# A change to a kernel

A Trainium2 kernel in raw Bass. Each change is traced through the code before it is run; then its result is given, and at the end why.

## The inputs

From the reference program:

~~~python
D_MODEL = 1024
BATCH = 1
SEQ = 512
DEPTH = 1
DEC_BATCH = 8
DEC_SEQ = 8
PAST_LEN = 512
PAGE_SIZE = 128
NSA_HEADS = 8
NSA_KV_HEADS = 2
NSA_GROUP = NSA_HEADS // NSA_KV_HEADS
HEAD_DIM = 64
CMP_LEN = 32
CMP_STRIDE = 16
CMP_HIDDEN = 4 * HEAD_DIM
SEL_BLOCK = 64
SEL_TOP = 16
WINDOW = 512
WIN_Q_BLOCK = 128
SEL_Q_BLOCK = 64
DN_HEADS = 8
DN_HEAD_DIM = 64
CONV_W = 4
DN_CHUNK = 64
NUM_BUCKETS = 32
MAX_DISTANCE = 128
N_GROUPS = 4
EXPERTS_PER_GROUP = 8
N_EXPERTS = N_GROUPS * EXPERTS_PER_GROUP
TOP_K_IN_GROUP = 2
D_EXPERT = D_MODEL // 4
EPS = 1e-6
NEG_INF = -1e30
F32 = jnp.float32
NSA_Q_DIM = NSA_HEADS * HEAD_DIM
NSA_KV_DIM = NSA_KV_HEADS * HEAD_DIM
DN_DIM = DN_HEADS * DN_HEAD_DIM
DN_CONV_DIM = 3 * DN_DIM
MIX_WIDTH = NSA_Q_DIM + DN_DIM
IN_SPLITS = (NSA_Q_DIM, NSA_KV_DIM, NSA_KV_DIM, NSA_KV_DIM, NSA_KV_DIM, NSA_KV_DIM, NSA_KV_DIM,
             3 * NSA_HEADS, DN_CONV_DIM, DN_HEADS, DN_HEADS, DN_DIM)
IN_DIM = sum(IN_SPLITS)
~~~

The reference program's inputs, by name, type and shape:

~~~text
x_prompt: float32 [1, 512, 1024]
x_sample: float32 [8, 8, 1024]
cache_cmp_k: float32 [1, 40, 128, 2, 64]
cache_cmp_v: float32 [1, 40, 128, 2, 64]
cache_sel_k: float32 [1, 40, 128, 2, 64]
cache_sel_v: float32 [1, 40, 128, 2, 64]
cache_win_k: float32 [1, 8, 512, 2, 64]
cache_win_v: float32 [1, 8, 512, 2, 64]
state_delta: float32 [1, 8, 8, 64, 64]
state_conv: float32 [1, 8, 3, 1536]
page_table: int32 [8, 4]
c_prompt: float32 [1, 1024]
c_sample: float32 [8, 1024]
rel_bias: float32 [32, 8]
w_ada: float32 [1, 1024, 6144]
b_ada: float32 [1, 6144]
norm_mix_g: float32 [1, 1024]
norm_ffn_g: float32 [1, 1024]
w_in: float32 [1, 1024, 3368]
cmp_pos_k: float32 [1, 32, 64]
cmp_w1_k: float32 [1, 2048, 256]
cmp_w2_k: float32 [1, 256, 64]
cmp_pos_v: float32 [1, 32, 64]
cmp_w1_v: float32 [1, 2048, 256]
cmp_w2_v: float32 [1, 256, 64]
conv_w: float32 [1, 4, 1536]
dn_a_log: float32 [1, 8]
dn_dt_bias: float32 [1, 8]
dn_norm_g: float32 [1, 64]
w_out: float32 [1, 1024, 1024]
router_group_w: float32 [1, 1024, 4]
router_group_b: float32 [1, 4]
router_expert_w: float32 [1, 1024, 32]
router_expert_b: float32 [1, 32]
expert_w_gate: float32 [1, 32, 1024, 256]
expert_w_up: float32 [1, 32, 1024, 256]
expert_w_down: float32 [1, 32, 256, 1024]
final_norm_g: float32 [1024]
~~~

## The kernel

This version passes the check below. Parts that the changes do not touch are left out, as marked.

~~~python
from contextlib import ExitStack
import math
import numpy as np
import concourse.bass as bass
from concourse import mybir
F32 = mybir.dt.float32
I32 = mybir.dt.int32
ALU = mybir.AluOpType
ACT = mybir.ActivationFunctionType
AX = mybir.AxisListType.X
P = 128
D = 1024
KD = D // P
# ... lines 14 to 16 left out
NTOK = SEQ + NB * TS
TILES = 5
# ... lines 19 to 38 left out
NE = 32
NG = 4
EPG = NE // NG
DE = D // 4
# ... lines 43 to 51 left out
NSEQ = NB + 1
RB_C = 519
# ... lines 54 to 58 left out
    half = BUCKETS // 2
    edges, last = [], -1
# ... lines 61 to 69 left out
    def __init__(self, eng, sem):
        self.eng, self.sem, self.n = eng, sem, 0
# ... lines 72 to 78 left out
    PS = m.PS
    c_in, const, ada_in, bada_in, rb_in = sem("c_in"), sem("const"), [sem(f"ada_in{i}") for i in range(4)], sem("bada_in"), sem("rb_in")
    ident_ok, silu_ok, cT_ps, cT_ok = sem("ident_ok"), sem("silu_ok"), sem("cT_ps"), sem("cT_ok")
# ... lines 82 to 186 left out
def stage_projection(nc, m, sb, sem, t, outs):
    PS = m.PS
    x_in, h_ok, hT_ps, hT_ok = [sem(f"x_in{i}") for i in range(TILES)], sem("h_ok"), sem("hT_ps"), sem("hT_ok")
    mod_in, masks, zeroed = sem("mod_in"), sem("masks"), sem("zeroed")
    w_in = [sem(f"w_in{i}") for i in range(3)]
# ... lines 192 to 204 left out
    own = ["v" if n % 2 else "a" for n in range(len(units))]
    before = lambda n, e: sum(o == e for o in own[:n + 1])
    with ExitStack() as ctx:
        wring = ctx.enter_context(nc.sbuf_tensor("wring", [P, 3, KD, ZB], F32))
        ssq = ctx.enter_context(nc.sbuf_tensor("ssq", [P, 3, TILES], F32))
# ... lines 210 to 212 left out
        mod = ctx.enter_context(nc.sbuf_tensor("mod01", [P, 2, 2, D], F32))
        zero = m.mixT[0:T, :, :].rearrange("p c n -> p (c n)")[:, 0:D]
        convw = ctx.enter_context(nc.sbuf_tensor("convw", [CW, CONVD], F32))
        block = ctx.enter_context(nc.Block())
        def evacuate(eng, n, copy, done):
# ... lines 218 to 228 left out
            else:
                r = ROWS[i]
                o = (0, ZA // 2, ZA)[g]
                src = PS[0:r, b, 0:w] if w <= 512 else PS[0:r, b:b + 2, 0:w // 2]
# ... lines 233 to 257 left out
        def _(pool):
            link = Chain(pool, masks)
            link(nc.gpsimd.memset(zero, 0.0))
            for i, c in enumerate((HD, TS)):
# ... lines 262 to 264 left out
                link(nc.gpsimd.affine_select(out=u, in_=u, compare_op=ALU.is_ge, fill=0.0, base=0,
                                             pattern=[[-c, nb], [0, c]], channel_multiplier=1))
                link(nc.gpsimd.affine_select(out=u, in_=u, compare_op=ALU.is_ge, fill=0.0, base=c - 1,
                                             pattern=[[c, nb], [0, c]], channel_multiplier=-1))
# ... lines 269 to 275 left out
            for l in range(6):
# ... lines 277 to 279 left out
                u = m.level[:, l, :].rearrange("p (b s j) -> p b s j", s=2, j=w)
                link(nc.gpsimd.affine_select(out=u, in_=u, compare_op=ALU.is_ge, fill=0.0, base=-w,
                                             pattern=[[-2 * w, nb], [-P, 2], [0, w]], channel_multiplier=1))
                link(nc.gpsimd.affine_select(out=u, in_=u, compare_op=ALU.is_ge, fill=0.0, base=2 * w - 1,
                                             pattern=[[2 * w, nb], [0, 2], [0, w]], channel_multiplier=-1))
            pool.wait_ge(z_ps, 1)
            xs = m.xs_dram.ap().rearrange("(j p) d -> j p d", p=T)
            for j in range(NT):
                pool.dma_start(xs[j], zero).then_inc(zeroed, 16)
            pool.wait_ge(zeroed, 16 * NT)
        @block.scalar
        def _(act):
            for i in range(PT):
                act.dma_start(x[:, i, :], t["x_prompt"][0, i * P:(i + 1) * P, :]).then_inc(x_in[i], 16)
            act.dma_start(x[0:NB * TS, PT, :], t["x_sample"].rearrange("b j d -> (b j) d")).then_inc(x_in[PT], 16)
            for i in range(TILES):
                r = ROWS[i]
                act.wait_ge(x_in[i], 16)
                nc.scalar.activation(PS[0:r, 6:8, :].rearrange("p b n -> p (b n)"), x[0:r, i, :], ACT.Square, accum_out=ssq[0:r, 0, i:i + 1]).then_inc(sq, 1)
                act.wait_ge(sq, i + 1)
                nc.scalar.activation(ssq[0:r, 1, i:i + 1], ssq[0:r, 0, i:i + 1], ACT.Sqrt, scale=1.0 / D, bias=m.eps[0:r, 0:1]).then_inc(rt, 1)
# ... lines 301 to 372 left out
def stage_conv(nc, m, sb, sem, t, outs):
    PS = m.PS
    conv_ok, silu_ok, sq_ok, rt_ok, sel_ok, selT_ps, selT_ok = [sem("c_" + x) for x in ("conv_ok", "silu_ok", "sq_ok", "rt_ok", "sel_ok", "selT_ps", "selT_ok")]
    inv_ok, inv_ps, y_ok, kv_ps, kv_a, kv_v = [sem("c_" + x) for x in ("inv_ok", "inv_ps", "y_ok", "kv_ps", "kv_a", "kv_v")]
# ... lines 377 to 381 left out
    QK = 2 * DNH * HD // P
    N = XW - CW + 1
    nh = NSEQ * (CW - 1)
    NR = 32 + DNH
# ... lines 386 to 523 left out
def stage_delta(nc, m, sb, sem, t, outs):
    PS = m.PS
# ... lines 526 to 533 left out
    LEVELS = [6] * PT + [3]
    M4 = DNH // 2
    R = NB * TS
    assert M4 <= PT and NB * R <= 512
    C2 = 2 * PT
    before = lambda i: sum(LEVELS[:i])
    scans = lambda i: min(2 * i, C2 + 1)
    with ExitStack() as ctx:
        def tb(name, shape):
            return ctx.enter_context(nc.sbuf_tensor(name, shape, F32))
# ... lines 544 to 551 left out
        dm, egb, bt, qk, T, Y, Pm = [tb("w_" + x, wide) for x in ("dm", "egb", "bt", "qk", "T", "Y", "Pm")]
# ... lines 553 to 570 left out
        every = lambda a, n: a.unsqueeze(1).to_broadcast([P, n, P])
# ... lines 572 to 985 left out
    PS = m.PS
    pt_in, raw_in, w_in = sem("c_pt_in"), [sem(f"c_raw_in{s}") for s in range(2)], [sem(f"c_w_in{s}") for s in range(2)]
# ... lines 988 to 991 left out
        def tb(name, shape, dt=F32):
            return ctx.enter_context(nc.sbuf_tensor(name, shape, dt))
        pt = tb("pt", [1, NB * PAGES], I32)
        raw = (m.pages[:, CMP_K], tb("cmp_v_pages", [P, NB * PAGES, P])[:, :, :])
        xT = tb("xT", [P, 2, NSEQ, NPAIR])
# ... lines 997 to 1138 left out
    PS = m.PS
# ... lines 1140 to 1178 left out
def stage_attention(nc, m, sb, sem, t, outs):
    PS = m.PS
    gate_out, gate_in, sg, qs_ok = sem("a_gate_out"), sem("a_gate_in"), sem("a_sg"), sem("a_qs_ok")
# ... lines 1182 to 1187 left out
    for kind, br, a, i in units:
# ... lines 1189 to 1194 left out
    ends = lambda u: units[u][1] == WIN and units[u][0] == "s"
# ... lines 1196 to 1204 left out
    with ExitStack() as ctx:
        def tb(name, shape):
            return ctx.enter_context(nc.sbuf_tensor(name, shape, F32))
        gate = tb("gate", [P, TILES, 24])
        gateS = tb("gateS", [P, NB // 2, 3])
        spare = [m.pages[:, x].rearrange("p j n -> p (j n)") for x in range(2)]
# ... lines 1211 to 1280 left out
        def _(dve):
# ... lines 1282 to 1321 left out
            def normalise(u):
# ... lines 1323 to 1327 left out
                if kind == "p":
# ... lines 1329 to 1331 left out
                    if br == CMP and i == 0:
                        link(ins)
                        ins = V.tensor_scalar(gr[:, u % 2, :], gr[:, u % 2, :], m.seen[:, 0:1], None, ALU.mult)
                    ins.then_inc(gr_ok, 1)
                    dve.wait_ge(gr_ok, u + 1)
                    for g in range(G // 2):
                        row = pr[:, u % 2, g * 512:g * 512 + w]
                        ins = V.tensor_scalar(row, row, gr[:, u % 2, g:g + 1], None, ALU.mult)
# ... lines 1340 to 1344 left out
            def outputs(u):
                kind, br, a, i = units[u]
# ... lines 1347 to 1370 left out
        def _(pe):
            MM = nc.tensor.matmul
            def scores(u):
                kind, br, a, i = units[u]
# ... lines 1375 to 1398 left out
            def turn(u):
                kind, br, a, i = units[u]
                pe.wait_ge(pn_v, u + 1)
                if kind == "p":
                    pe.wait_ge(pn_a, u + 1)
                for n in of("k", u):
                    if n >= 2:
                        pe.wait_ge(pt_a, n - 1)
                    for x, j in enumerate(pieces[n][2]):
                        kw = keys[u][j]
                        if kind == "p":
                            for g in range(G):
                                last = nc.tensor.transpose(PS[0:kw, 4 + n % 2, g * P:(g + 1) * P], pr[:, u % 2, g * 512 + j * P:g * 512 + j * P + kw], m.ident[:, :])
                        else:
                            last = nc.tensor.transpose(PS[0:kw, 4 + n % 2, x * P:(x + 1) * P], pr[:, u % 2, j * P:j * P + kw], m.ident[:, :])
                    last.then_inc(pt_ps, 1)
            def values(u):
                kind, br, a, i = units[u]
# ... lines 1417 to 1438 left out
            def finish(u):
# ... lines 1440 to 1442 left out
                for r in range(2):
                    last = nc.tensor.transpose(PS[:, 4 + n % 2, r * 64:(r + 1) * 64], oS[:, r, :, :].rearrange("p u d -> p (u d)"), m.ident[0:64, 0:64])
                last.then_inc(pt_ps, 1)
            for s in range(len(units) + 2):
                if s < len(units):
                    scores(s)
                if s >= 2 and ends(s - 2):
                    finish(s - 2)
# ... lines 1451 to 1472 stand in the diff
        rw = tb("rw", [P, KD, NG + NE])
        rb = tb("rb", [P, NG + NE])
        ssq = tb("ssq_r", [P, 3, TILES])
# ... lines 1476 to 1484 stand in the diff
        oh8 = tb("oh8", [P, 2, TILES, EPG])
        p12 = tb("p12", [P, 2, TILES])
# ... lines 1487 to 1498 stand in the diff
            for half in range(2):
                sp.dma_start(wo[:, :, half * 512:(half + 1) * 512], t["w_out"][0].rearrange("(c p) n -> p c n", p=P)[:, :, half * 512:(half + 1) * 512]).then_inc(w_in[half], 16)
            for i in range(PT):
# ... lines 1502 to 1521 stand in the diff
                for c in range(TOPK):
                    pool.indirect_dma_start(m.xs_dram.ap(), bass.IndirectOffsetOnAxis(ap=m.pos[0:r, c * TILES + i:c * TILES + i + 1], axis=0),
                                            h2[0:r, i, :], None).then_inc(m.xs_out, 16)
        @block.tensor
        def _(pe):
            MM = nc.tensor.matmul
            for i in range(TILES + 1):
                if i < TILES:
# ... lines 1530 to 1532 left out
                    for half in range(2):
                        if i == 0:
                            pe.wait_ge(w_in[half], 16)
                        for c in range(8):
                            last = MM(PS[0:r, b + half, :], m.mixT[:, c, i * P:i * P + r], wo[:, c, half * 512:(half + 1) * 512], start=(c == 0), stop=(c == 7))
                    last.then_inc(y_ps, 1)
                if i:
                    j = i - 1
                    r = ROWS[j]
                    pe.wait_ge(h_ok, j + 1)
                    if j:
                        pe.wait_ge(hT_ok, j)
                    for k in range(KD):
                        last = nc.tensor.transpose(PS[:, 4 + k // 4, (k % 4) * P:(k % 4) * P + r], h2[0:r, j, k * P:(k + 1) * P], m.ident[0:r, 0:r])
                    last.then_inc(hT_ps, 1)
                    pe.wait_ge(hT_ok, j + 1)
                    if j == 0:
                        pe.wait_ge(r_in, 64)
                    for k in range(KD):
# ... lines 1552 to 1563 stand in the diff
                r = ROWS[i]
                act.wait_ge(x2_ok, i + 1)
                nc.scalar.activation(h2[0:r, i, :], m.x2[0:r, i, :], ACT.Square, accum_out=ssq[0:r, 0, i:i + 1]).then_inc(sq_ok, 1)
                act.wait_ge(sq_ok, i + 1)
                nc.scalar.activation(ssq[0:r, 1, i:i + 1], ssq[0:r, 0, i:i + 1], ACT.Sqrt, scale=1.0 / D, bias=m.eps[0:r, 0:1]).then_inc(rt_ok, 1)
# ... lines 1569 to 1573 left out
        def _(dve):
            V = nc.vector
            link = Chain(dve, chain)
            dve.wait_ge(x_in, 16 * TILES)
            dve.wait_ge(mod_in, 16 * SPREAD_DMAS)
            link(V.memset(lg[:, :, :], 0.0))
            for i in range(TILES):
                r, b, v = ROWS[i], 2 * (i % 2), VAR[i]
                dve.wait_ge(y_ps, i + 1)
                link(V.tensor_tensor(h2[0:r, i, :], PS[0:r, b:b + 2, :].rearrange("p b n -> p (b n)"), mod[0:r, v, 0, :], ALU.mult))
# ... lines 1584 to 1598 stand in the diff
            def first_of(dst, val, top, tmp_, n):
                link(V.tensor_tensor(tmp_, val, bc(top, n), ALU.is_equal))
                link(V.tensor_tensor(tmp_, tmp_, dn(n), ALU.mult))
                link(V.tensor_reduce(s1[:, :], tmp_, AX, ALU.max))
                link(V.tensor_tensor(dst, tmp_, bc(s1[:, :], n), ALU.is_equal))
            link(V.tensor_reduce(wgt[:, :], g4, AX, ALU.max))
            first_of(oh4[:, :, :], g4, wgt[:, :], a4[:, :, :], NG)
            V.tensor_tensor(e4[:, :, :], g4, bc(wgt[:, :], NG), ALU.subtract).then_inc(exp_in, 1)
# ... lines 1607 to 1610 left out
            V.tensor_tensor(pe8[:, :, :], le[:, :, :], bc(s1[:, :], EPG), ALU.subtract).then_inc(exp_in, 1)
# ... lines 1612 to 1618 left out
            for c in range(TOPK):
                link(V.tensor_reduce(p12[:, c, :], pe8[:, :, :], AX, ALU.max))
                first_of(oh8[:, c], pe8[:, :, :], p12[:, c, :], a8[:, :, :], EPG)
                if c == 0:
                    link(V.scalar_tensor_tensor(out=pe8[:, :, :], in0=oh8[:, 0], scalar=-2.0, in1=pe8[:, :, :], op0=ALU.mult, op1=ALU.add))
            link(V.tensor_tensor(s1[:, :], p12[:, 0, :], p12[:, 1, :], ALU.add))
            link(V.reciprocal(s1[:, :], s1[:, :]))
            link(V.tensor_tensor(s1[:, :], s1[:, :], wgt[:, :], ALU.mult))
            for c in range(TOPK):
                link(V.tensor_tensor(m.choice[:, c, :], p12[:, c, :], s1[:, :], ALU.mult))
                link(V.tensor_tensor(E[:, c].rearrange("p i (g e) -> p i g e", g=NG), oh4[:, :, :].unsqueeze(3).to_broadcast([P, TILES, NG, EPG]),
# ... lines 1630 to 1638 stand in the diff
            for s in (1, 2, 4, 8, 16):
                link(V.tensor_copy(ends[:, 1 - a, 0:s], ends[:, a, 0:s]))
# ... lines 1641 to 1653 stand in the diff
            link(V.tensor_scalar(tef[:, :], tef[:, :], float(NE - 1), None, ALU.min))
# ... lines 1655 to 1835 stand in the diff
    with ExitStack() as ctx:
        def tb(name, shape):
            return ctx.enter_context(nc.sbuf_tensor(name, shape, F32))
        mod, fg = m.mod_f, m.fg
        rows = tb("rows", [P, TOPK, 2, D])
        junk = tb("junk_f", [P, D])
        ssq = tb("ssq_f", [P, 3, TILES])
        block = ctx.enter_context(nc.Block())
        @block.sync
        def _(sp):
            for i in range(TILES):
                sp.wait_ge(o_ok, i + 1)
                if i < PT:
                    sp.dma_start(outs[0][0, i * P:(i + 1) * P, :], m.x2[:, i, :]).then_inc(out_done, 16)
                else:
                    sp.dma_start(outs[1].rearrange("b j d -> (b j) d"), m.x2[0:NB * TS, i, :]).then_inc(out_done, 16)
# ... lines 1852 to 1890 left out
def build(nc, ins, outs):
    t = ins
    with ExitStack() as ctx:
        def sb(name, shape, dt=F32):
            return ctx.enter_context(nc.sbuf_tensor(name, shape, dt))
        held = []
        def sem(name):
            held.append(nc.alloc_semaphore(name))
            return held[-1]
        def stage(function):
            function(nc, m, sb, sem, t, outs)
# ... lines 1902 to 1905 left out
        m.PS = ctx.enter_context(nc.psum_tensor("PS", [P, 8, 512], F32))
        m.rows_out = nc.alloc_semaphore("rows_out")
        m.ident = sb("ident", [P, P])
        m.ones = sb("ones", [P, P])
        m.before = sb("before", [P, P])
        m.eps = sb("eps", [P, 3])
        m.seen = sb("seen", [P, 1])
        m.gate_dram = nc.dram_tensor("gate_dram", [NB * TS, 24], F32)
        m.xs_dram = nc.dram_tensor("xs_dram", [NT * T, D], F32)
# ... lines 1915 to 1921 stand in the diff
        m.mod_dram = nc.dram_tensor("mod_dram", [NSEQ, 6 * D], F32)
        stage(lambda *a: stage_modulation(*a[:5]))
        with ExitStack() as att:
            m.z = att.enter_context(nc.sbuf_tensor("z", [P, TILES, ZW], F32))
            m.qT = att.enter_context(nc.sbuf_tensor("qT", [P, G, NTOK], F32))
            with ExitStack() as dn:
# ... lines 1928 to 1933 left out
                m.convwT = dn.enter_context(nc.sbuf_tensor("convwT", [P, 12, CW], F32))
                m.xc = dn.enter_context(nc.sbuf_tensor("xc", [P, 12, CW - 1 + SEQ + NB * (TS + CW - 1)], F32))
                stage(stage_projection)
                with nc.sbuf_tensor("yT", [P, 12, NPAD], F32) as m.yT, nc.sbuf_tensor("kvt", [P, TILES, 2 * DNH * HD], F32) as m.kvt:
# ... lines 1938 to 1941 left out
            m.V = att.enter_context(nc.sbuf_tensor("V", [P, 2, NB * PAGES, P], F32))
            m.Vn = att.enter_context(nc.sbuf_tensor("Vn", [TS, 2, NB, P], F32))
            m.biasS = att.enter_context(nc.sbuf_tensor("biasS", [P, 2, LS], F32))
            m.pages = att.enter_context(nc.sbuf_tensor("pages", [P, 2, NB * PAGES, P], F32))
            stage(stage_compress)
            m.KT = att.enter_context(nc.sbuf_tensor("KT", [P, 2, NSEQ, LS], F32))
            m.strip = att.enter_context(nc.sbuf_tensor("strip", [P, H, STRIP], F32))
            stage(stage_keys)
# ... lines 1950 to 1955 stand in the diff
        m.fg = sb("fg", [P, D])
        stage(stage_experts)
        stage(stage_final)
_INS = ['x_prompt', 'x_sample', 'cache_cmp_k', 'cache_cmp_v', 'cache_sel_k', 'cache_sel_v', 'cache_win_k', 'cache_win_v',
        'state_delta', 'state_conv', 'page_table', 'c_prompt', 'c_sample', 'rel_bias', 'w_ada', 'b_ada', 'norm_mix_g',
        'norm_ffn_g', 'w_in', 'cmp_pos_k', 'cmp_w1_k', 'cmp_w2_k', 'cmp_pos_v', 'cmp_w1_v', 'cmp_w2_v', 'conv_w', 'dn_a_log',
        'dn_dt_bias', 'dn_norm_g', 'w_out', 'router_group_w', 'router_group_b', 'router_expert_w', 'router_expert_b',
# ... lines 1963 to 1965 left out
def kernel(**inputs):
# ... lines 1967 to 1971 left out
    arrays, ins = {}, {}
    for name in _INS:
        a = _np.ascontiguousarray(inputs[name])
        arrays[f"in_{name}_dram"] = a
        ins[name] = nc.dram_tensor(f"in_{name}_dram", a.shape, _mybir.dt.from_np(a.dtype), kind="ExternalInput").ap()
# ... lines 1977 to 1980 left out
~~~

## The check

Each version is built for the chip and then run in the instruction-level simulator with its race detector on. The run must end, and the outputs must be finite and agree with the reference within bounds. A version can fail by a data race, a semaphore race, a deadlock, NaN or inf, wrong values, a read of memory that it has not written, or a refusal by the build. The simulator fills memory that was never written with NaN and refuses most reads of bytes that still belong to an earlier tile.

## Change 1, to the kernel above

~~~diff
--- before.py
+++ after.py
@@ -1451,22 +1451,40 @@
                 if 1 <= s <= len(units):
                     turn(s - 1)
                     values(s - 1)
-T = 128
+T = 64
 TOPK = 2
-NT = (TOPK * NTOK + NE * (T - 1)) // T
+NOV = TOPK * NTOK // (T + 1)
+NT = NE + NOV
 RING = 4
-TURNS = -(-NT // RING)
-FRONT = NT - NT // RING
+KOV = -(-NTOK // T) - 1
+DC = DE // P
+SLOT = 2 * KD * DE + DC * D
+BEFORE = [RING + k * (NE - 1 - RING) // (NOV - 1) for k in range(NOV)]
+ORDER = [x for e in range(NE) for x in [("over", o) for o in range(NOV) if BEFORE[o] == e] + [("base", e)]]
+def place(kind, x):
+    return ORDER.index((kind, x))
+def slot_parts(slot):
+    wg = slot[:, 0:KD * DE].rearrange("p (k n) -> p k n", n=DE)
+    wu = slot[:, KD * DE:2 * KD * DE].rearrange("p (k n) -> p k n", n=DE)
+    wd = slot[:, 2 * KD * DE:].rearrange("p (c n) -> p c n", n=D)
+    return wg, wu, wd
+def load_base(sp, m, t, e):
+    s = e % RING
+    wg, wu, wd = slot_parts(m.ring[:, s])
+    sp.dma_start(wg, t["expert_w_gate"][0, e].rearrange("(p k) n -> p k n", k=KD)).then_inc(m.bw_in[s], 16)
+    sp.dma_start(wu, t["expert_w_up"][0, e].rearrange("(p k) n -> p k n", k=KD)).then_inc(m.bw_in[s], 16)
+    sp.dma_start(wd, t["expert_w_down"][0, e].rearrange("(p c) n -> p c n", c=DC)).then_inc(m.bw_in[s], 16)
 def stage_route(nc, m, sb, sem, t, outs):
     PS = m.PS
     w_in, x_in, mod_in, r_in = [sem(f"r_w_in{x}") for x in range(2)], sem("r_x_in"), sem("r_mod_in"), sem("r_r_in")
+    m.bw_in = [nc.alloc_semaphore(f"bw_in{s}") for s in range(RING)]
     y_ps, x2_ok, sq_ok, rt_ok, h_ok, hT_ps, hT_ok, lg_ps = [sem("r_" + x) for x in ("y_ps", "x2_ok", "sq_ok", "rt_ok", "h_ok", "hT_ps", "hT_ok", "lg_ps")]
     chain, pch, exp_in, exp_ok, cnt_ok, cnt_ps, pos_ok = [sem("r_" + x) for x in ("chain", "pch", "exp_in", "exp_ok", "cnt_ok", "cnt_ps", "pos_ok")]
-    KMAX = -(-NTOK // T)
     with ExitStack() as ctx:
         def tb(name, shape, dt=F32):
             return ctx.enter_context(nc.sbuf_tensor(name, shape, dt))
-        wo = tb("wo", [P, 8, D])
+        wo = m.ring[:, 2:4, :].rearrange("p s n -> p (s n)")[:, 0:8 * D].rearrange("p (c n) -> p c n", c=8)
+        ht = tb("h2_tmp", [P, D])
         mod = tb("mod_r", [P, 2, 3, D])
         h2 = m.h2
         hT = tb("h2T", [P, 2, KD, P])
@@ -1476,9 +1494,9 @@
         lg = tb("lg", [P, TILES, NG + NE])
         it = tb("it", [P, NE], I32)
         down = tb("down", [P, NE])
-        kt = tb("kt", [P, KMAX])
-        iti = tb("iti", [1, TURNS, RING], I32)
-        itf = tb("itf", [1, TURNS * RING])
+        kt = tb("kt", [P, KOV])
+        own = tb("own", [P, NE])
+        itf = tb("itf", [1, NOV])
         a4, oh4, e4 = tb("a4", [P, TILES, NG]), tb("oh4", [P, TILES, NG]), tb("e4", [P, TILES, NG])
         s1, wgt = tb("s1", [P, TILES]), tb("wgt", [P, TILES])
         le, pe8, a8 = tb("le", [P, TILES, EPG]), tb("pe8", [P, TILES, EPG]), tb("a8", [P, TILES, EPG])
@@ -1487,12 +1505,14 @@
         E = tb("E", [P, 2, TILES, NE])
         C = tb("C", [P, TILES, NE])
         tmp = tb("tmp_r", [P, TILES, NE])
-        big = tb("big", [P, NE, KMAX])
+        part = tb("part", [P, TILES + 1, NE])
+        big = tb("big", [P, NE, KOV])
+        slot = tb("slot", [P, TILES, NE])
         ends = tb("ends", [P, 2, NE])
         base = tb("base", [P, NE])
         posf = tb("posf", [P, 2, TILES])
-        tef = tb("tef", [1, TURNS * RING])
-        bige = tb("bige", [1, TURNS * RING, NE])
+        tef = tb("tef", [1, NOV])
+        bige = tb("bige", [1, NOV, NE])
         block = ctx.enter_context(nc.Block())
         @block.sync
         def _(sp):
@@ -1502,20 +1522,26 @@
                 sp.dma_start(m.x2[:, i, :], t["x_prompt"][0, i * P:(i + 1) * P, :]).then_inc(x_in, 16)
             sp.dma_start(m.x2[0:NB * TS, PT, :], t["x_sample"].rearrange("b j d -> (b j) d")).then_inc(x_in, 16)
             spread_rows(sp, m, mod, 2, 3, mod_in)
-            sp.dma_start(rw[:, :, 0:NG], t["router_group_w"][0].rearrange("(k p) n -> p k n", p=P)).then_inc(r_in, 16)
-            sp.dma_start(rw[:, :, NG:], t["router_expert_w"][0].rearrange("(k p) n -> p k n", p=P)).then_inc(r_in, 16)
+            sp.dma_start(rw[:, :, 0:NG], t["router_group_w"][0].rearrange("(p k) n -> p k n", k=KD)).then_inc(r_in, 16)
+            sp.dma_start(rw[:, :, NG:], t["router_expert_w"][0].rearrange("(p k) n -> p k n", k=KD)).then_inc(r_in, 16)
             sp.dma_start(rb[:, 0:NG], t["router_group_b"][0].partition_broadcast(P)).then_inc(r_in, 16)
             sp.dma_start(rb[:, NG:], t["router_expert_b"][0].partition_broadcast(P)).then_inc(r_in, 16)
+            load_base(sp, m, t, 0)
+            load_base(sp, m, t, 1)
+            sp.wait_ge(y_ps, TILES)
+            load_base(sp, m, t, 2)
+            load_base(sp, m, t, 3)
         @block.gpsimd
         def _(pool):
             link = Chain(pool, pch)
             link(nc.gpsimd.iota(it[:, :], pattern=[[-1, NE]], base=NE, channel_multiplier=0))
             link(nc.gpsimd.tensor_copy(down[:, :], it[:, :]))
-            link(nc.gpsimd.iota(it[:, 0:KMAX], pattern=[[T, KMAX]], base=0, channel_multiplier=0))
-            link(nc.gpsimd.tensor_copy(kt[:, :], it[:, 0:KMAX]))
-            link(nc.gpsimd.iota(iti[:, :, 0:RING - 1], pattern=[[RING - 1, TURNS], [1, RING - 1]], base=0, channel_multiplier=0))
-            link(nc.gpsimd.iota(iti[:, :, RING - 1], pattern=[[1, TURNS]], base=FRONT, channel_multiplier=0))
-            link(nc.gpsimd.tensor_copy(itf[:, :], iti[:, :, :].rearrange("p t k -> p (t k)")))
+            link(nc.gpsimd.iota(it[:, 0:KOV], pattern=[[T, KOV]], base=T, channel_multiplier=0))
+            link(nc.gpsimd.tensor_copy(kt[:, :], it[:, 0:KOV]))
+            link(nc.gpsimd.iota(it[0:1, 0:NOV], pattern=[[1, NOV]], base=0, channel_multiplier=0))
+            link(nc.gpsimd.tensor_copy(itf[:, :], it[0:1, 0:NOV]))
+            link(nc.gpsimd.iota(it[:, :], pattern=[[T, NE]], base=0, channel_multiplier=0))
+            link(nc.gpsimd.tensor_copy(own[:, :], it[:, :]))
             pool.wait_ge(pos_ok, 1)
             for i in range(TILES):
                 r = ROWS[i]
@@ -1552,12 +1578,9 @@
                         last = MM(PS[0:r, 6, j * 40:j * 40 + NG + NE], hT[:, j % 2, k, 0:r], rw[:, k, :], start=(k == 0), stop=(k == KD - 1))
                     last.then_inc(lg_ps, 1)
             pe.wait_ge(cnt_ok, 1)
-            for i in range(TILES):
-                for j in range(i + 1):
-                    MM(PS[:, 7, i * NE:(i + 1) * NE], m.before[:, :] if j == i else m.ones[:, :], C[:, j, :], start=(j == 0), stop=(j == i))
-            for j in range(TILES):
-                last = MM(PS[:, 7, TILES * NE:(TILES + 1) * NE], m.ones[:, :], C[:, j, :], start=(j == 0), stop=(j == TILES - 1))
-            last.then_inc(cnt_ps, 1)
+            MM(PS[:, 7, 0:TILES * NE], m.before[:, :], C[:, :, :].rearrange("p i e -> p (i e)"), start=True, stop=False, skip_group_check=True)
+            pe.wait_ge(cnt_ok, 2)
+            MM(PS[:, 7, 0:(TILES + 1) * NE], m.ones[:, :], part[:, :, :].rearrange("p i e -> p (i e)"), start=False, stop=True, skip_group_check=True).then_inc(cnt_ps, 1)
         @block.scalar
         def _(act):
             for i in range(TILES):
@@ -1584,15 +1607,17 @@
                 V.tensor_tensor(m.x2[0:r, i, :], m.x2[0:r, i, :], h2[0:r, i, :], ALU.add).then_inc(x2_ok, 1)
                 dve.wait_ge(rt_ok, i + 1)
                 link(V.reciprocal(ssq[0:r, 2, i:i + 1], ssq[0:r, 1, i:i + 1]))
-                link(V.scalar_tensor_tensor(out=h2[0:r, i, :], in0=m.x2[0:r, i, :], scalar=ssq[0:r, 2, i:i + 1], in1=mod[0:r, v, 2, :], op0=ALU.mult, op1=ALU.mult))
-                V.tensor_tensor(h2[0:r, i, :], h2[0:r, i, :], mod[0:r, v, 1, :], ALU.add).then_inc(h_ok, 1)
+                link(V.scalar_tensor_tensor(out=ht[0:r, :], in0=m.x2[0:r, i, :], scalar=ssq[0:r, 2, i:i + 1], in1=mod[0:r, v, 2, :], op0=ALU.mult, op1=ALU.mult))
+                by_p = lambda a: a.rearrange("r (p k) -> r p k", k=KD)
+                V.tensor_tensor(h2[0:r, i, :].rearrange("r (k p) -> r p k", k=KD), by_p(ht[0:r, :]), by_p(mod[0:r, v, 1, :]), ALU.add).then_inc(h_ok, 1)
                 dve.wait_ge(hT_ps, i + 1)
                 V.tensor_copy(hT[:, i % 2, :, 0:r], PS[:, 4:6, :].rearrange("p b (k n) -> p (b k) n", n=P)[:, :, 0:r]).then_inc(hT_ok, 1)
             dve.wait_ge(lg_ps, TILES)
             for i in range(TILES):
                 r = ROWS[i]
                 link(V.tensor_tensor(lg[0:r, i, :], PS[0:r, 6, i * 40:i * 40 + NG + NE], rb[0:r, :], ALU.add))
-            dve.wait_ge(pch, 7)
+            dve.wait_ge(pch, 8)
+            link(V.memset(part[:, 0, :], 0.0))
             g4 = lg[:, :, 0:NG]
             bc = lambda a, n: a.unsqueeze(2).to_broadcast([P, TILES, n])
             dn = lambda n: down[:, NE - n:].unsqueeze(1).to_broadcast([P, TILES, n])
@@ -1630,9 +1655,16 @@
                                      oh8[:, c].unsqueeze(2).to_broadcast([P, TILES, NG, EPG]), ALU.mult))
             link(V.memset(E[NB * TS:P, :, PT, :], 0.0))
             V.tensor_tensor(C[:, :, :], E[:, 0], E[:, 1], ALU.add).then_inc(cnt_ok, 1)
+            dve.wait_ge(cnt_ok, 1)
+            link(V.tensor_copy(part[:, 1, :], C[:, 0, :]))
+            for i in range(1, TILES):
+                ins = V.tensor_tensor(part[:, i + 1, :], part[:, i, :], C[:, i, :], ALU.add)
+                if i < TILES - 1:
+                    link(ins)
+            ins.then_inc(cnt_ok, 1)
             dve.wait_ge(cnt_ps, 1)
-            link(V.tensor_tensor(big[:, :, :], PS[:, 7, TILES * NE:(TILES + 1) * NE].unsqueeze(2).to_broadcast([P, NE, KMAX]),
-                                 kt[:, :].unsqueeze(1).to_broadcast([P, NE, KMAX]), ALU.is_gt))
+            link(V.tensor_tensor(big[:, :, :], PS[:, 7, TILES * NE:(TILES + 1) * NE].unsqueeze(2).to_broadcast([P, NE, KOV]),
+                                 kt[:, :].unsqueeze(1).to_broadcast([P, NE, KOV]), ALU.is_gt))
             link(V.tensor_reduce(base[:, :], big[:, :, :], AX, ALU.add))
             link(V.tensor_copy(ends[:, 0, :], base[:, :]))
             a = 0
@@ -1641,13 +1673,18 @@
                 link(V.tensor_tensor(ends[:, 1 - a, s:NE], ends[:, a, s:NE], ends[:, a, 0:NE - s], ALU.add))
                 a = 1 - a
             link(V.tensor_tensor(base[:, :], ends[:, a, :], base[:, :], ALU.subtract))
-            link(V.tensor_scalar(base[:, :], base[:, :], float(T), None, ALU.mult))
+            link(V.tensor_scalar(base[:, :], base[:, :], float(NE - 1), float(T), ALU.add, ALU.mult))
+            link(V.tensor_tensor(base[:, :], base[:, :], own[:, :], ALU.subtract))
+            ranks = PS[:, 7, 0:TILES * NE].rearrange("p (i e) -> p i e", e=NE)
+            every = lambda x: x[:, :].unsqueeze(1).to_broadcast([P, TILES, NE])
+            link(V.scalar_tensor_tensor(out=tmp[:, :, :], in0=ranks, scalar=float(T), in1=every(base), op0=ALU.is_ge, op1=ALU.mult))
+            link(V.tensor_tensor(slot[:, :, :], ranks, every(own), ALU.add))
+            link(V.tensor_tensor(slot[:, :, :], slot[:, :, :], tmp[:, :, :], ALU.add))
             for c in range(TOPK):
-                link(V.tensor_tensor(tmp[:, :, :], PS[:, 7, 0:TILES * NE].rearrange("p (i e) -> p i e", e=NE), base[:, :].unsqueeze(1).to_broadcast([P, TILES, NE]), ALU.add))
-                link(V.tensor_tensor(tmp[:, :, :], tmp[:, :, :], E[:, c], ALU.mult))
+                link(V.tensor_tensor(tmp[:, :, :], slot[:, :, :], E[:, c], ALU.mult))
                 link(V.tensor_reduce(posf[:, c, :], tmp[:, :, :], AX, ALU.add))
             V.tensor_copy(m.pos[:, :], posf[:, :, :].rearrange("p c i -> p (c i)")).then_inc(pos_ok, 1)
-            link(V.tensor_tensor(bige[:, :, :], ends[0:1, a, :].unsqueeze(1).to_broadcast([1, TURNS * RING, NE]), itf[:, :].unsqueeze(2).to_broadcast([1, TURNS * RING, NE]), ALU.is_le))
+            link(V.tensor_tensor(bige[:, :, :], ends[0:1, a, :].unsqueeze(1).to_broadcast([1, NOV, NE]), itf[:, :].unsqueeze(2).to_broadcast([1, NOV, NE]), ALU.is_le))
             link(V.tensor_reduce(tef[:, :], bige[:, :, :], AX, ALU.add))
             link(V.tensor_scalar(itf[:, :], tef[:, :], float(NE), None, ALU.is_lt))
             link(V.tensor_copy(m.te[:, 1, :], itf[:, :]))
@@ -1655,181 +1692,181 @@
             link(V.tensor_copy(m.te[:, 0, :], tef[:, :]))
 def stage_experts(nc, m, sb, sem, t, outs):
     PS = m.PS
-    w_in = [sem(f"e_w_in{i}") for i in range(RING)]
-    x_in, y_out = [sem(f"e_x_in{i}") for i in range(2)], [sem(f"e_y_out{i}") for i in range(2)]
-    t_ps, t_ok, gu_ps, silu_ok, he_ok, dn_ps, y_a, y_v = [sem("e_" + x) for x in ("t_ps", "t_ok", "gu_ps", "silu_ok", "he_ok", "dn_ps", "y_a", "y_v")]
+    x_in, xo_in, ow_in, y_out = [sem(f"e_x_in{i}") for i in range(2)], sem("e_xo_in"), sem("e_ow_in"), [sem(f"e_y_out{i}") for i in range(2)]
+    t_ps, t_ok, gu_ps, silu_ok, he_ok, h_ps, hT_ok, dn_ps, y_ok = [sem("e_" + x) for x in ("t_ps", "t_ok", "gu_ps", "silu_ok", "he_ok", "h_ps", "hT_ok", "dn_ps", "y_ok")]
     f_in = sem("e_f_in")
-    DC = DE // P
+    R = slice(0, T)
+    Q = slice(T, 2 * T)
+    EDGE = 16
     with ExitStack() as ctx:
         def tb(name, shape):
             return ctx.enter_context(nc.sbuf_tensor(name, shape, F32))
-        wg, wu, wd = tb("wg", [P, RING, KD, DE]), tb("wu", [P, RING, KD, DE]), tb("wd", [P, RING, DC, D])
-        xr, xT = tb("xr", [T, 2, D]), tb("xsT", [P, 2, KD, T])
-        sg, he = tb("sg", [P, 2, DC * T]), tb("he", [P, 2, DC * T])
-        yr = tb("yr", [T, 2, D])
+        over = tb("over", [P, SLOT])
+        spare = m.mixT[:, :, :].rearrange("p c n -> p (c n)")
+        xr = spare[0:T, 0:2 * D].rearrange("p (k n) -> p k n", k=2)
+        xo = spare[0:T, 2 * D:3 * D]
+        xT = spare[:, 3 * D:4 * D].rearrange("p (k c n) -> p k c n", k=2, c=KD)
+        sg, he = tb("sg", [P, 2, DE]), tb("he", [P, 2, DC, P])
+        heT = tb("heT", [P, 2, DC, T])
+        yr = tb("yr", [P, 2, D // 2])
         block = ctx.enter_context(nc.Block())
+        xs = m.xs_dram.ap().rearrange("(j p) d -> j p d", p=T)
+        ys = m.ys_dram.ap().rearrange("(j p) d -> j p d", p=T)
         @block.sync
         def _(sp):
-            def step(s):
-                if not s.exists(0):
-                    return
-                if s.is_step(1):
-                    sp.wait_ge(m.xs_out, 16 * TILES * TOPK)
-                s.wait(sp, dn_ps, s.tile(-RING + 1))
-                e = sp.value_load(s.at(m.te[0:1, 0, :], 1), min_val=0, max_val=NE - 1)
-                skip = {}
-                if s.may_be_unused():
-                    used = sp.value_load(s.at(m.te[0:1, 1, :], 1), min_val=0, max_val=1)
-                    skip = dict(cond=used > 0, cond_hint=True)
-                k = s.slot(0, RING)
-                sp.dma_start(wg[:, k], t["expert_w_gate"][0, bass.ds(e, 1)].rearrange("o (k p) n -> p (o k) n", p=P), **skip).then_inc(w_in[k], 16)
-                sp.dma_start(wu[:, k], t["expert_w_up"][0, bass.ds(e, 1)].rearrange("o (k p) n -> p (o k) n", p=P), **skip).then_inc(w_in[k], 16)
-                sp.dma_start(wd[:, k], t["expert_w_down"][0, bass.ds(e, 1)].rearrange("o (c p) n -> p (o c) n", p=P), **skip).then_inc(w_in[k], 16)
-            run_steps(nc, sp, step)
+            for n, (kind, x) in enumerate(ORDER):
+                if kind == "base" and x >= RING:
+                    sp.wait_ge(dn_ps, place("base", x - RING) + 1)
+                    load_base(sp, m, t, x)
+                for o in range(NOV):
+                    if kind == "base" and x == BEFORE[o] - 1:
+                        if o == 0:
+                            sp.wait_ge(m.xs_out, 16 * TILES * TOPK)
+                        else:
+                            sp.wait_ge(dn_ps, place("over", o - 1) + 1)
+                        e = sp.value_load(m.te[0:1, 0, o:o + 1], min_val=0, max_val=NE - 1)
+                        used = sp.value_load(m.te[0:1, 1, o:o + 1], min_val=0, max_val=1)
+                        skip = dict(cond=used > 0, cond_hint=True)
+                        wg, wu, wd = slot_parts(over)
+                        sp.dma_start(xo, xs[NE + o], **skip).then_inc(xo_in, 16)
+                        sp.dma_start(wg, t["expert_w_gate"][0, bass.ds(e, 1)].rearrange("o (p k) n -> p (o k) n", k=KD), **skip).then_inc(ow_in, 16)
+                        sp.dma_start(wu, t["expert_w_up"][0, bass.ds(e, 1)].rearrange("o (p k) n -> p (o k) n", k=KD), **skip).then_inc(ow_in, 16)
+                        sp.dma_start(wd, t["expert_w_down"][0, bass.ds(e, 1)].rearrange("o (p c) n -> p (o c) n", c=DC), **skip).then_inc(ow_in, 16)
         @block.gpsimd
         def _(pool):
             pool.wait_ge(m.xs_out, 16 * TILES * TOPK)
-            def step(s):
-                if not s.exists(0):
-                    return
-                s.wait(pool, t_ps, s.tile(-1))
-                k = s.slot(0, 2)
-                pool.dma_start(xr[:, k, :], s.rows(m.xs_dram, 0)).then_inc(x_in[k], 16)
-            run_steps(nc, pool, step)
+            for e in range(NE):
+                if e >= 2:
+                    pool.wait_ge(t_ps, place("base", e - 2) + 1)
+                pool.dma_start(xr[:, e % 2, :], xs[e]).then_inc(x_in[e % 2], 16)
         @block.tensor
         def _(pe):
             MM = nc.tensor.matmul
-            def unless_empty(s, d, products):
-                if s.is_late(d):
-                    used = pe.value_load(s.at(m.te[0:1, 1, :], 1, d), min_val=0, max_val=1)
+            def turn(n):
+                kind, x = ORDER[n]
+                if kind == "base":
+                    pe.wait_ge(x_in[x % 2], 16 * (x // 2 + 1))
+                    src = xr[:, x % 2, :]
+                else:
+                    pe.wait_ge(xo_in, 16 * (x + 1))
+                    src = xo
+                if n >= 2:
+                    pe.wait_ge(t_ok, n - 1)
+                for c in range(KD):
+                    last = nc.tensor.transpose(PS[:, n % 2, c * T:(c + 1) * T], src[:, c * P:(c + 1) * P], m.ident[R, R])
+                last.then_inc(t_ps, 1)
+            def gate_up(n):
+                kind, x = ORDER[n]
+                b = 2 + n % 2
+                pe.wait_ge(t_ok, n + 1)
+                if n >= 2:
+                    pe.wait_ge(he_ok, n - 1)
+                def products(wg, wu, lo, hi):
+                    for q in range(KD):
+                        s = dict(start=(q == 0), stop=(q == KD - 1))
+                        if lo == 0:
+                            MM(PS[R, b, 0:DE], xT[:, n % 2, q, :], wg[:, q, :], **s)
+                        last = MM(PS[Q, b, lo:hi], xT[:, n % 2, q, :], wu[:, q, lo:hi], **s)
+                    return last
+                if kind == "base":
+                    pe.wait_ge(m.bw_in[x % RING], 48 * (x // RING + 1))
+                    wg, wu, wd = slot_parts(m.ring[:, x % RING])
+                    products(wg, wu, 0, DE).then_inc(gu_ps, 1)
+                else:
+                    pe.wait_ge(ow_in, 48 * (x + 1))
+                    wg, wu, wd = slot_parts(over)
+                    used = pe.value_load(m.te[0:1, 1, x:x + 1], min_val=0, max_val=1)
                     with pe.If(used > 0):
-                        products()
+                        products(wg, wu, 0, DE - EDGE)
+                    products(wg, wu, DE - EDGE, DE).then_inc(gu_ps, 1)
+            def hidden_turn(n):
+                pe.wait_ge(he_ok, n + 1)
+                if n >= 2:
+                    pe.wait_ge(hT_ok, n - 1)
+                for c in range(DC):
+                    last = nc.tensor.transpose(PS[:, 4 + n % 2, c * T:(c + 1) * T], he[Q, n % 2, c, :], m.ident[Q, Q])
+                last.then_inc(h_ps, 1)
+            def down(n):
+                kind, x = ORDER[n]
+                b = 6 + n % 2
+                pe.wait_ge(hT_ok, n + 1)
+                if n >= 2:
+                    pe.wait_ge(y_ok, n - 1)
+                half = D // 2
+                def products(wd, lo, hi):
+                    for c in range(DC):
+                        s = dict(start=(c == 0), stop=(c == DC - 1))
+                        if lo == 0:
+                            MM(PS[R, b, :], heT[:, n % 2, c, :], wd[:, c, 0:half], **s)
+                        last = MM(PS[Q, b, lo:hi], heT[:, n % 2, c, :], wd[:, c, half + lo:half + hi], **s)
+                    return last
+                if kind == "base":
+                    products(slot_parts(m.ring[:, x % RING])[2], 0, half).then_inc(dn_ps, 1)
                 else:
-                    products()
-            def rows_in(s, d):
-                s.wait(pe, x_in[s.slot(d, 2)], s.fills(d, 2) * 16)
-            def turn(s, d):
-                k = s.slot(d, 2)
-                for c in range(KD):
-                    last = nc.tensor.transpose(PS[:, c // 4, (c % 4) * P:(c % 4) * P + T], xr[:, k, c * P:(c + 1) * P], m.ident[0:T, 0:T])
-                last.then_inc(t_ps, 1)
-            def gate_up(s):
-                k, k2 = s.slot(0, RING), s.slot(0, 2)
-                s.wait(pe, t_ok, s.tile(1))
-                s.wait(pe, w_in[k], s.fills(0, RING) * 48)
-                s.wait(pe, he_ok, s.tile(-1))
-                def product(j, c, q):
-                    return MM(PS[:, 2 + k2, (j * DC + c) * T:(j * DC + c + 1) * T], (wg, wu)[j][:, k, q, c * P:(c + 1) * P], xT[:, k2, q, :], start=(q == 0), stop=(q == KD - 1))
-                products = [(j, c, q) for j in range(2) for c in range(DC) for q in range(KD)]
-                unless_empty(s, 0, lambda: [product(*x) for x in products[:-KD]])
-                last = [product(*x) for x in products[-KD:]][-1]
-                last.then_inc(gu_ps, 1)
-            def down(s):
-                k, k2 = s.slot(-1, RING), s.slot(-1, 2)
-                s.wait(pe, he_ok, s.tile(0))
-                s.wait(pe, y_a, s.tile(-2))
-                s.wait(pe, y_v, s.tile(-2))
-                def product(half):
-                    return [MM(PS[0:T, 4 + 2 * k2 + half, :], he[:, k2, c * T:(c + 1) * T], wd[:, k, c, half * 512:(half + 1) * 512], start=(c == 0), stop=(c == DC - 1)) for c in range(DC)][-1]
-                unless_empty(s, -1, lambda: product(0))
-                last = product(1)
-                last.then_inc(dn_ps, 1)
-            def step(s):
-                if s.is_step(0):
-                    rows_in(s, 0)
-                    turn(s, 0)
-                if s.exists(0):
-                    gate_up(s)
-                if s.exists(1):
-                    rows_in(s, 1)
-                    turn(s, 1)
-                if s.exists(-1):
-                    down(s)
-            run_steps(nc, pe, step)
+                    wd = slot_parts(over)[2]
+                    used = pe.value_load(m.te[0:1, 1, x:x + 1], min_val=0, max_val=1)
+                    with pe.If(used > 0):
+                        products(wd, 0, half - EDGE)
+                    products(wd, half - EDGE, half).then_inc(dn_ps, 1)
+            turn(0)
+            for n in range(NT):
+                gate_up(n)
+                if n + 1 < NT:
+                    turn(n + 1)
+                if n:
+                    down(n - 1)
+                hidden_turn(n)
+            down(NT - 1)
         @block.scalar
         def _(act):
-            def step(s):
-                if s.exists(0):
-                    k = s.slot(0, 2)
-                    s.wait(act, gu_ps, s.tile(1))
-                    s.wait(act, he_ok, s.tile(-1))
-                    nc.scalar.activation(sg[:, k, :], PS[:, 2 + k, 0:DC * T], ACT.Silu).then_inc(silu_ok, 1)
-                if s.exists(-1):
-                    k = s.slot(-1, 2)
-                    s.wait(act, dn_ps, s.tile(0))
-                    s.wait(act, y_out[k], (s.fills(-1, 2) - 1) * 16)
-                    nc.scalar.copy(yr[:, k, 0:512], PS[0:T, 4 + 2 * k, :]).then_inc(y_a, 1)
-                    s.wait(act, y_a, s.tile(0))
-                    s.wait(act, y_v, s.tile(0))
-                    act.dma_start(s.rows(m.ys_dram, -1), yr[:, k, :]).then_inc(y_out[k], 16)
+            def store(n):
+                kind, x = ORDER[n]
+                act.wait_ge(dn_ps, n + 1)
+                if n >= 2:
+                    act.wait_ge(y_out[n % 2], 32 * (n // 2))
+                nc.scalar.copy(yr[:, n % 2, :], PS[:, 6 + n % 2, :]).then_inc(y_ok, 1)
+                act.wait_ge(y_ok, n + 1)
+                skip = {}
+                if kind == "over":
+                    used = act.value_load(m.te[0:1, 1, x:x + 1], min_val=0, max_val=1)
+                    skip = dict(cond=used > 0, cond_hint=True)
+                row = ys[x if kind == "base" else NE + x]
+                for half in range(2):
+                    act.dma_start(row[:, half * (D // 2):(half + 1) * (D // 2)], yr[half * T:(half + 1) * T, n % 2, :], **skip).then_inc(y_out[n % 2], 16)
             spread_rows(act, m, m.mod_f, 5, 1, f_in)
             act.dma_start(m.fg[:, :], t["final_norm_g"].partition_broadcast(P)).then_inc(f_in, 16)
-            run_steps(nc, act, step)
+            for n in range(NT):
+                act.wait_ge(gu_ps, n + 1)
+                if n >= 2:
+                    act.wait_ge(he_ok, n - 1)
+                nc.scalar.activation(sg[Q, n % 2, :], PS[R, 2 + n % 2, 0:DE], ACT.Silu).then_inc(silu_ok, 1)
+                if n:
+                    store(n - 1)
+            store(NT - 1)
             act.wait_ge(f_in, 16 * (SPREAD_DMAS + 1))
             for k in range(2):
-                act.wait_ge(y_out[k], 16 * ((NT - k + 1) // 2))
+                act.wait_ge(y_out[k], 32 * ((NT - k + 1) // 2))
         @block.vector
         def _(dve):
             V = nc.vector
-            def take_x(s, d):
-                k = s.slot(d, 2)
-                s.wait(dve, t_ps, s.tile(d + 1))
-                s.wait(dve, gu_ps, s.tile(d - 1))
-                V.tensor_copy(xT[:, k], PS[:, 0:2, :].rearrange("p b (c n) -> p (b c) n", n=P)[:, :, 0:T]).then_inc(t_ok, 1)
-            def step(s):
-                if s.is_step(0):
-                    take_x(s, 0)
-                if s.exists(0):
-                    k = s.slot(0, 2)
-                    s.wait(dve, silu_ok, s.tile(1))
-                    s.wait(dve, dn_ps, s.tile(-1))
-                    V.tensor_tensor(he[:, k, :], sg[:, k, :], PS[:, 2 + k, DC * T:2 * DC * T], ALU.mult).then_inc(he_ok, 1)
-                if s.exists(1):
-                    take_x(s, 1)
-                if s.exists(-1):
-                    k = s.slot(-1, 2)
-                    s.wait(dve, dn_ps, s.tile(0))
-                    s.wait(dve, y_out[k], (s.fills(-1, 2) - 1) * 16)
-                    V.tensor_copy(yr[:, k, 512:], PS[0:T, 5 + 2 * k, :]).then_inc(y_v, 1)
-            run_steps(nc, dve, step)
-class Step:
-    def __init__(self, turn, k):
-        self.turn, self.k = turn, k
-    def tile(self, d):
-        return self.turn * RING + (self.k + d)
-    def slot(self, d, ring):
-        return (self.k + d) % ring
-    def fills(self, d, ring):
-        return self.turn * (RING // ring) + ((self.k + d) // ring + 1)
-    def is_step(self, n):
-        return isinstance(self.turn, int) and self.tile(0) == n
-    def exists(self, d):
-        return not isinstance(self.turn, int) or 0 <= self.tile(d) < NT
-    def may_be_unused(self):
-        return not isinstance(self.turn, int) or self.turn > 0 and self.sorted_tile(0) >= TOPK * NTOK // T
-    def wait(self, eng, sem, value):
-        if not isinstance(value, int) or value > 0:
-            eng.wait_ge(sem, value)
-    def at(self, ap, n, d=0):
-        s = self.tile(d)
-        return ap[:, s:s + n] if isinstance(s, int) else ap[:, bass.ds(s, n)]
-    def is_late(self, d):
-        return (self.k + d) % RING == RING - 1 and (not isinstance(self.turn, int) or self.tile(d) >= RING)
-    def sorted_tile(self, d):
-        turn, k = self.turn + (self.k + d) // RING, (self.k + d) % RING
-        return turn + FRONT if k == RING - 1 else turn * (RING - 1) + k
-    def rows(self, dram, d):
-        s = self.sorted_tile(d)
-        ap = dram.ap().rearrange("(j p) d -> j p d", p=T)
-        return ap[s] if isinstance(s, int) else ap[bass.ds(s, 1)].rearrange("o p d -> (o p) d")
-def run_steps(nc, eng, step):
-    for k in range(RING):
-        step(Step(0, k))
-    with nc.Fori(1, (NT - 1) // RING, engines=[eng.engine]) as turn:
-        for k in range(RING):
-            step(Step(turn, k))
-    for s in range((NT - 1) // RING * RING, NT + 1):
-        step(Step(s // RING, s % RING))
+            def take_x(n):
+                dve.wait_ge(t_ps, n + 1)
+                if n >= 2:
+                    dve.wait_ge(gu_ps, n - 1)
+                V.tensor_copy(xT[:, n % 2], PS[:, n % 2, :].rearrange("p (c n) -> p c n", n=T)).then_inc(t_ok, 1)
+            take_x(0)
+            for n in range(NT):
+                if n + 1 < NT:
+                    take_x(n + 1)
+                dve.wait_ge(silu_ok, n + 1)
+                if n >= 2:
+                    dve.wait_ge(h_ps, n - 1)
+                by_p = lambda a: a.rearrange("t (p c) -> t p c", c=DC)
+                V.tensor_tensor(he[Q, n % 2].rearrange("t c p -> t p c"), by_p(sg[Q, n % 2, :]), by_p(PS[Q, 2 + n % 2, 0:DE]), ALU.mult).then_inc(he_ok, 1)
+                dve.wait_ge(h_ps, n + 1)
+                if n >= 2:
+                    dve.wait_ge(dn_ps, n - 1)
+                V.tensor_copy(heT[:, n % 2], PS[:, 4 + n % 2, 0:DC * T].rearrange("p (c n) -> p c n", n=T)).then_inc(hT_ok, 1)
 def stage_final(nc, m, sb, sem, t, outs):
     a_in, o_ok, out_done, sq, rt, chain = [sem("f_" + x) for x in ("a_in", "o_ok", "out_done", "sq", "rt", "chain")]
     row_in = [[sem(f"f_row{c}{k}") for k in range(2)] for c in range(TOPK)]
@@ -1915,7 +1952,7 @@
         m.ys_dram = nc.dram_tensor("ys_dram", [NT * T, D], F32)
         m.pos = sb("pos", [P, TOPK * TILES], I32)
         m.choice = sb("choice", [P, TOPK, TILES])
-        m.te = sb("te", [1, 2, TURNS * RING], I32)
+        m.te = sb("te", [1, 2, NOV], I32)
         m.mixT = sb("mixT", [P, 8, NTOK])
         m.rb_dram = nc.dram_tensor("rb_dram", [2, H, RB_W], F32)
         m.rb_rep = nc.dram_tensor("rb_rep", [P + TS, H * RB_W], F32)
@@ -1950,6 +1987,7 @@
             stage(stage_attention)
         m.x2 = sb("x2", [P, TILES, D])
         m.h2 = sb("h2", [P, TILES, D])
+        m.ring = sb("ring", [P, RING, SLOT])
         m.xs_out = nc.alloc_semaphore("xs_out")
         stage(stage_route)
         m.mod_f = sb("mod_f", [P, 2, 1, D])
~~~

### Trace

1. The diff in order.
   - Constants: T becomes 64. NOV, NT = NE + NOV, KOV, SLOT, BEFORE and ORDER are new, with `slot_parts` and `load_base`.
   - Route: `m.bw_in` semaphores; `wo` as a view of ring slots 2 and 3; `ht`, `own`, `part`, `slot`; smaller `kt`, `itf`, `tef`, `bige`.
   - Route sync queue: `(p k)` router weights, and four expert loads, two of them after `y_ps`.
   - Route gpsimd: new iotas, eight chain links.
   - Route tensor: counting in bank 7 by two matmuls, with `cnt_ok` reaching 2.
   - Route vector: permuted `h2`, prefix `part`, new position arithmetic.
   - Experts: all five queues rewritten over `over`, `spare` (mixT), `sg`, `he`, `heT`, `yr` and PSUM banks 0 to 7.
   - Build: `m.te` of NOV columns and `m.ring`.

2. Constants. NTOK = 512 + 8*8 = 576. NOV = 1152 // 65 = 17, NT = 49, KOV = 8. Do 17 overflow tiles suffice? A load of k overflow tiles over m experts needs at least 64k + m rows; k = 18 needs more than 1152, so 17 is the most. SLOT = 2*8*256 + 2*1024 = 6144 floats, 24 KiB; the ring is 98304 bytes.

3. Does route fit in SBUF? Persistent: ident, ones and before 1536, small tensors about 232, mixT 18432, x2 and h2 40960, ring 98304, in all about 159464. Route: `ht` 4096, `mod` 24576, `hT` 8192, `rw` 1152, `bige` 2176, and the rest about 8012, in all about 48204. The sum is 207668 bytes against about 208 KiB usable (the Trainium skill's SBUF page). It fits among the printed tensors, padding aside. Experts: 159464 + 12288 (`mod_f`, `fg`) + 24576 + 2048 + 2048 + 1024 + 4096 = 205544, which also fits.

4. Does loading ring slots 2 and 3 overwrite `wo`? `wo` needs 8192 of their 12288 floats. `sp.wait_ge(y_ps, TILES)` needs the fifth output product, the last reader of `wo`, and matmuls complete in program order. Slots 0 and 1 are disjoint from it. Closed.

5. Counting. The first matmul has `start=True` and covers columns 0 to 159; the second has `start=False` and covers 0 to 191. The Trainium skill's PSUM page says the first flag clears the bits of the whole bank, so 160 to 191 are overwritten and 0 to 159 are added to. `part[:, 0]` is memset and `part[:, 5]` holds the total. The tensor queue waits `cnt_ok` 2 before reading `part`. `pch` counts iota and copy four times, 8, which matches `dve.wait_ge(pch, 8)`.

6. Positions. A rank below 64 gives 64e + rank. A rank of 64 or more adds (start + 31)*64 - 64e, giving (start + 31)*64 + rank; rank 64 lands at (start + 32)*64, the first overflow tile of that expert. Correct.

7. Router permutation: `h2` position k*128 + p holds feature p*8 + k, and `rw[p, k]` holds row p*8 + k. They match. `ht` is reused only after `hT_ps` of the preceding tile, which follows `h_ok`.

8. Operands in experts. Transposes fill 8*64 = 512 columns, one bank. Outputs start at partition 0 or 64, and `he[Q]` pairs with `m.ident[Q, Q]`. The two products in a bank use different quadrants, so their flags do not meet. `spare` uses 4096 of mixT's 4608 floats. Nothing here is refused by a stated rule.

9. ORDER by hand. BEFORE[k] = 4 + k*27 // 16: 4, 5, 7, 9, 10, ..., 31. So ORDER is base 0, 1, 2, 3 at n = 0 to 3, over 0 at n = 4, base 4 at n = 5, over 1 at n = 6, base 5 at n = 7, and at the end over 16 at 47 and base 31 at 48.

10. Sync queue. At base 3, o = 0 waits on `m.xs_out` and loads over 0. At base 4 it waits for `dn_ps` 1 and loads slot 0. Then `x == BEFORE[1] - 1` holds, so `sp.wait_ge(dn_ps, place("over", 0) + 1)` asks for 5. Only after that is `sp.dma_start(xo, xs[NE + o], **skip).then_inc(xo_in, 16)` issued for o = 1.

11. Does the tensor queue reach dn_ps = 5 without over 1? The loop body is `gate_up(n)`, `turn(n + 1)`, `down(n - 1)`, `hidden_turn(n)`. Trip n = 3 runs turn(4), needing `xo_in` 16, which o = 0 supplies with no `dn_ps` wait beyond xs_out. Trip n = 4 runs gate_up(4), turn(5) on base 4's rows (from gpsimd, waiting `t_ps` place(base 2) + 1 = 3), and down(3); `dn_ps` is 4. Trip n = 5 runs gate_up(5), whose weights need `bw_in[0]` at 96, issued before the wait for 5. Next comes turn(6): over 1, so `pe.wait_ge(xo_in, 16 * (x + 1))` asks for 32. The value is 16.

12. Can anything else move either count? `xo_in` is incremented only by the sync queue's `xo` DMA. `dn_ps` is incremented only at the end of `down`, and the fifth increment is down(4), behind turn(6) on the same in-order queue. The tensor engine's reorder window pulls ahead weight loads only and passes no wait. The sync queue waits for 5, the tensor queue for 32: a cycle. The `cond=used > 0` skip does not help, since the wait before it is unconditional.

13. A middle pair for comparison: over 1 and over 2 have BEFORE 5 and 7. Order: over 1 at 6, base 5 at 7, base 6 at 8, over 2 at 9. Over 2's load waits for `dn_ps` 7 from down(6), which runs in trip 7, before turn(9) in trip 8. Spacing of two is safe; spacing of one (4 to 5, 9 to 10 and so on) is not. The last pair, 29 and 31, is safe.

14. Stores: `y_out` gains 32 per turn in a slot and the waits ask 32*(n // 2), consistent. The `he`, `heT` and `yr` waits show no break before the stop.

15. Weighing: the allocation total has a few KiB of room and the route arithmetic holds. The cycle at turn(6) depends on static order alone and should stop every run whatever the routing. The forecast is a deadlock in the expert stage, with sync at `dn_ps` 5 and tensor at `xo_in` 32.

Verdict before the run: it deadlocks (chance of passing: 4 in 100).

### Result

The version deadlocked.

~~~text
DeadlockException: Deadlock detected!
simulate(): machine quiescent with 5 timeline(s) still parked — deadlock:
  Core 0: PE waits for SP, SP waits for PE.
  The program has branches, so an instruction said to be still to come may never run.
  Core 0: PE is stuck at I-8833 (EventSemaphore, just before kernel.py:1756): e_xo_in (Sem104) is 16 and must be >= 32. SP I-7827 (DMACopy, kernel.py:1731) would add 16, but comes 7 instructions after I-7804, where SP is stuck; 15 more instructions would add to it.
  Core 0: SP is stuck at I-7804 (TensorLoad, kernel.py:1727): e_dn_ps (Sem119) is 4 and must be >= 5. PE I-8862 (Matmult, kernel.py:1801) would add 1, but comes 20 instructions after I-8833, where PE is stuck; 44 more instructions would add to it.
  Core 0: PL is stuck at I-8550 (DMACopy, kernel.py:1741): e_t_ps (Sem112) is 6 and must be >= 8. PE I-8841 (Matmult, kernel.py:1756) would add 1, but comes 8 instructions after I-8833, where PE is stuck; 42 more instructions would add to it.
  Core 0: DVE is stuck at I-11936 (EventSemaphore, just before kernel.py:1856): e_t_ps (Sem112) is 6 and must be >= 7. PE I-8841 (Matmult, kernel.py:1756) would add 1, but comes 8 instructions after I-8833, where PE is stuck; 42 more instructions would add to it.
  Core 0: ACT is stuck at I-11167 (EventSemaphore, just before kernel.py:1827): e_dn_ps (Sem119) is 4 and must be >= 5. PE I-8862 (Matmult, kernel.py:1801) would add 1, but comes 20 instructions after I-8833, where PE is stuck; 44 more instructions would add to it.
~~~

## Trying a fix

Steps 10 to 12 found it: `e_xo_in` 16 of 32 is over 1's missing row load, and SP's `e_dn_ps` 4 of 5 is down(4), behind turn(6). `xo` is free after turn(4), so its wait belongs on `t_ps`; only the `over` weights need `dn_ps`.

~~~diff
--- before.py
+++ after.py
@@ -1724,5 +1724,5 @@
                             sp.wait_ge(m.xs_out, 16 * TILES * TOPK)
                         else:
-                            sp.wait_ge(dn_ps, place("over", o - 1) + 1)
+                            sp.wait_ge(t_ps, place("over", o - 1) + 1)
                         e = sp.value_load(m.te[0:1, 0, o:o + 1], min_val=0, max_val=NE - 1)
                         used = sp.value_load(m.te[0:1, 1, o:o + 1], min_val=0, max_val=1)
@@ -1730,4 +1730,6 @@
                         wg, wu, wd = slot_parts(over)
                         sp.dma_start(xo, xs[NE + o], **skip).then_inc(xo_in, 16)
+                        if o:
+                            sp.wait_ge(dn_ps, place("over", o - 1) + 1)
                         sp.dma_start(wg, t["expert_w_gate"][0, bass.ds(e, 1)].rearrange("o (p k) n -> p (o k) n", k=KD), **skip).then_inc(ow_in, 16)
                         sp.dma_start(wu, t["expert_w_up"][0, bass.ds(e, 1)].rearrange("o (p k) n -> p (o k) n", k=KD), **skip).then_inc(ow_in, 16)
~~~

With overflow turns at n and n + 2, turn(n + 2) now needs turn(n) and not down(n), and gate_up(n + 2) needs down(n), which runs a trip earlier. The next base load follows that same wait and is first needed at gate_up(n + 3). `xo` and `over` keep a wait on their last readers. No space is added. The main risk is a wrong value or a read of unwritten bytes in the turns that the deadlock hid. Chance of passing: 80 in 100.

The patched version passed the check.

The run confirms that the build accepts both edits and that the check ends with outputs in bounds; the patched version was not run on a chip. It cures the fault: the wait put right before each load into `xo` after the first is now on the transpose of the overflow tile before it, and the weights in `over` keep their wait on `down`. No order beyond what the two buffers need is added, and no part of the change is given up. The two edits were tested only together, on one set of inputs.

## Why change 1 failed

The code sets the rule: an in-order queue passes no unmet wait, so a wait must not stand before a load that the other queue needs in order to reach the awaited increment. Before the change the two reuses were apart: gpsimd loaded each tile's rows behind `t_ps`, and sync loaded weights into a ring of four behind `dn_ps`. Putting the overflow rows behind the weights' wait joined them.

A chip would hang too (not run): the waits are in the program, and the Trainium skill's page on debugging hangs names unsatisfiable semaphore waits as a cause.

The trace in hindsight. The forecast was right, and steps 10 to 12 decided it. Step 13 recounts correctly: with a spacing of two, `down(6)` runs in trip 7 and `turn(9)` in trip 8. One detail of step 1 is false: `kt` does not get smaller but grows, from `KMAX` = 5 columns (576 rows in tiles of 128) to `KOV` = 8. The three added columns are 12 bytes per partition, and the build accepted the allocations of step 3. The first run stopped before the outputs could be compared. The patched version ran to the end within bounds, which bears out the position arithmetic of step 6 and the later trips of step 14 for the inputs checked.

To carry over. When one wait guards several loads in a software-pipelined loop, find for each load its first consumer and check that the awaited increment comes before that consumer on the in-order queue, at the smallest spacing of the schedule.
